# Two-layer hybrid backbone with long convolution, attention, gated recurrence and MLPs

A Trainium2 kernel in raw Bass, and a series of changes to it. Each change is traced through the code, then its result is given.

SP streams raw weight blocks into a four-slot `ring`, and most blocks hold two 128-column units. For each unit, ScalarE's `hi_unit` writes a float32r upper half into one of two weight slots and increments `wh_ready`. GpSimd's `lo_unit` then writes the remainder and increments `wl_ready`, after which TensorE's `split` lets the projection run. Each finished tile increments `acc_full`, and its consumer on ScalarE or VectorE increments `acc_free`. Each MLP runs four chunks of sixteen units, while VectorE does the residuals, the squared sums and, in the first MLP, the products on `araw`.

## The inputs

The reference program's inputs, by name, type and shape:

~~~text
x: float32 [1, 512, 1024]
c: float32 [1, 1024]
ctx: float32 [1, 256, 1024]
c_ctx: float32 [1024]
ada_w: float32 [2, 1024, 6144]
ada_b: float32 [2, 6144]
norm1_g: float32 [2, 1024]
norm2_g: float32 [2, 1024]
mlp_w1: float32 [2, 1024, 4096]
mlp_w2: float32 [2, 4096, 1024]
final_g: float32 [1024]
ev_w_in: float32 [1, 1024, 3072]
ev_w_out: float32 [1, 1024, 1024]
hy_short_w: float32 [1, 3, 1536]
hy_short_b: float32 [1, 1536]
hy_f_w1: float32 [1, 33, 64]
hy_f_b1: float32 [1, 64]
hy_f_w2: float32 [1, 64, 64]
hy_f_b2: float32 [1, 64]
hy_f_w3: float32 [1, 64, 2048]
hy_f_b3: float32 [1, 2048]
hy_f_freq: float32 [1, 64]
hy_f_decay: float32 [1, 2, 2, 512]
hy_bias: float32 [1, 2, 512]
df_lq1: float32 [1, 64]
df_lk1: float32 [1, 64]
df_lq2: float32 [1, 64]
df_lk2: float32 [1, 64]
df_subln_g: float32 [1, 128]
od_w_in: float32 [1, 1024, 2560]
od_w_out: float32 [1, 1280, 1024]
rg_conv_w: float32 [1, 4, 1280]
rg_conv_b: float32 [1, 1280]
rg_wa: float32 [1, 2, 16, 80, 80]
rg_ba: float32 [1, 2, 1280]
rg_wx: float32 [1, 2, 16, 80, 80]
rg_bx: float32 [1, 2, 1280]
rg_lam: float32 [1, 2, 1280]
~~~

## The kernel

This version passes the check below. Parts that the changes do not touch are left out, as marked.

~~~python
import math
from contextlib import ExitStack
import numpy as np
import concourse.bass as bass
from concourse import mybir
F32 = mybir.dt.float32
F32R = mybir.dt.float32r
ALU = mybir.AluOpType
ACT = mybir.ActivationFunctionType
AX = mybir.AxisListType
P = 128
D = 1024
KT = D // P
LAT, CTX = 512, 256
TOK = LAT + CTX
TT = TOK // P
LT, CT = LAT // P, CTX // P
EPS = 1e-6
CH = 512
CHT = CH // P
HEADS = 4
HD = 64
DFF = 4096
DR = 1280
RT = DR // P
RB = 80
NCHUNK = 4
WCOLS = 256
RING = 4
LAM_INIT = 0.8 - 0.6 * math.exp(-0.3 * 0)
ADA_BLOCKS = 6 * D // WCOLS
EVIN_COLS = (0, 1, 10, 11, 2, 3, 4, 5, 6, 7, 8, 9)
B_ADA0 = 0
B_EVIN = B_ADA0 + ADA_BLOCKS
B_EVOUT = B_EVIN + 12
B_MLP0 = B_EVOUT + 4
B_ODIN = B_MLP0 + 32
B_ODOUT = B_ODIN + 10
B_MLP1 = B_ODOUT + 8
BLOCKS = B_MLP1 + 32
U_EVIN = 0
U_EVOUT = U_EVIN + 24
U_MLP0 = U_EVOUT + 8
U_ODIN = U_MLP0 + 64
U_ODOUT = U_ODIN + 20
U_MLP1 = U_ODOUT + 8
ADA_PER_CHUNK = ADA_BLOCKS // NCHUNK
ADA_LOAD = (1, 4, 6, 8, 12, 14)
ADA_AFTER = (1, 3, 5, 9, 11, 13)
TILES = {}
_order = []
for _name, _n, _by in (("xt", KT, "a"), ("khat", 24, "a"), ("hyv", 4, "d"), ("v", 4, "a"), ("hyx", 8, "d"), ("qk", 8, "a"),
                       ("inv0", 4, "d"), ("inv1", 4, "d"), ("wout", KT, "d"),
                       ("mlp0", 0, "")):
    TILES[_name] = len(_order)
    _order += [_by] * _n
_order += (["a"] * 8 + ["d"] * 8) * NCHUNK
for _name, _n, _by in (("g", RT, "a"), ("x", RT, "d"), ("gates", 40, "a"), ("odout", KT, "d"), ("mlp1", 0, "")):
    TILES[_name] = len(_order)
    _order += [_by] * _n
_order += (["a"] * 8 + ["d"] * 8) * NCHUNK
TILES["out"] = len(_order)
_order += ["a"] * LT
UNIT_TILE = ([TILES["hyv"] + _j for _j in range(24)] + [TILES["wout"] + _j for _j in range(8)]
             + [TILES["mlp0"] + _j for _j in range(64)] + [TILES["g"] + _j for _j in range(20)]
             + [TILES["odout"] + _j for _j in range(8)] + [TILES["mlp1"] + _j for _j in range(64)])
LAST_UNIT = {}
for _b, _u, _n, _per in ((B_EVIN, U_EVIN, 12, 2), (B_EVOUT, U_EVOUT, 4, 2), (B_MLP0, U_MLP0, 32, 2),
                         (B_ODIN, U_ODIN, 10, 2), (B_ODOUT, U_ODOUT, 8, 1), (B_MLP1, U_MLP1, 32, 2)):
    for _j in range(_n):
        LAST_UNIT[_b + _j] = _u + _per * (_j + 1) - 1
FREED = []
_count = {"a": 0, "d": 0}
for _by in _order:
    _count[_by] += 1
    FREED.append((_by, _count[_by]))
ROWS = [
    [("ada_b0", 48), ("ada_b1", 48), ("c", 8), ("c_ctx", 8)],
    [("norm1_0", 8), ("norm1_1", 8), ("norm2_0", 8), ("norm2_1", 8), ("final", 8), ("short_w", 36), ("short_b", 12),
     ("subln", 1)],
    [("conv_w", 40), ("conv_b", 10), ("ba", 20), ("bx", 20), ("lam", 20)],
]
COL = {}
for _i, _rows in enumerate(ROWS):
    _at = 0
    for _name, _n in _rows:
        COL[_name] = (_i, _at, _n)
        _at += _n
CHUNK_T = 5
RECTS = []
PAIRS = []
for _b in range(8):
    _cuts = sorted({RB * _b, RB * (_b + 1)} | {128 * k for k in range(6) if RB * _b < 128 * k < RB * (_b + 1)})
    _parts = list(zip(_cuts[:-1], _cuts[1:]))
    for _r in _parts:
        for _c in _parts:
            RECTS.append((_b, _r[0], _r[1], _c[0], _c[1]))
            _pair = (_c[0] // 128, _r[0] // 128)
            if _pair not in PAIRS:
                PAIRS.append(_pair)
PAIRS.sort()
NP_ = len(PAIRS)
GATE_TILES = [(ch, d, m) for ch in range(2) for d in range(2) for m in range(CHUNK_T)]
GROUPS = [GATE_TILES[a:a + n] for q in range(4) for a, n in ((5 * q, 3), (5 * q + 3, 2))]
def constants():
    out = {}
    feats = []
    for n in (LAT, CTX):
        t = np.arange(n, dtype=np.float64) / n
        ang = 2.0 * np.pi * t[:, None] * np.arange(1, 17)
        feats.append(np.concatenate([t[:, None], np.cos(ang), np.sin(ang)], -1))
    out["k_feats"] = np.concatenate(feats, 0).T
    for n, s in ((LAT, "lat"), (CTX, "ctx")):
        t = np.arange(n)[:, None].astype(np.float64)
        k = np.arange(n)[None, :].astype(np.float64)
        whole = np.pi * t * (2 * k + 1) / (2 * n)
        half = np.pi * (2 * t + 1) * (2 * k + 1) / (4 * n)
        out["k_fil_" + s] = np.stack([np.cos(whole), np.sin(whole)]).reshape(2, n // P, P, n)
        out["k_con_" + s] = np.stack([np.cos(half), np.sin(half)]).reshape(2, n // P, P, n)
    out["k_negt"] = -np.concatenate([np.arange(LAT) / LAT, np.arange(CTX) / CTX]).reshape(TT, P).T
    freqs = 10000.0 ** (-np.arange(0, 32, 2) / 32.0)
# ... lines 122 to 133 left out
def backbone(nc, A, out):
    C = {n: A[n] for n in A if n.startswith("k_")}
    with ExitStack() as ctx:
        def sb(name, shape, at=ctx, dt=F32):
            return at.enter_context(nc.sbuf_tensor(name, shape, dt))
        def sem(name):
            return ctx.enter_context(nc.semaphore(name))
        XT = sb("XT", [P, KT, TOK])
# ... lines 142 to 154 left out
        acc = ctx.enter_context(nc.psum_tensor("acc", [P, 2, 1024], F32))
        M = ctx.enter_context(nc.psum_tensor("M", [P, 4, 512], F32))
        Mf = M[:, :, :].rearrange("p a b -> p (a b)")
        with ExitStack() as s:
# ... lines 159 to 174 left out
            KS = 4
            kst = sb("kst", [P, KS, CH], s)
            aacc0 = sb("aacc0", [P, 2, WCOLS], s)
            arow = sb("arow", [2, WCOLS], s)
            with ExitStack() as s2:
                xin = sb("xin", [P, TT, D], s2)
            with ExitStack() as s2:
                hsum = sb("hsum", [P, TT, CH], s2)
                hdif = sb("hdif", [P, TT, CH], s2)
        with ExitStack() as s:
            vt = sb("vt", [P, TT, CH], s)
            qk = sb("qk", [P, 8, TOK], s)
            V = sb("V", [P, TT, CH], s)
            with ExitStack() as s2:
                xn = sb("xn", [P, 2, KT, TOK], s2, F32R)
                ws_e = sb("ws_e", [P, 2, 2, KT * P], s2, F32R)
# ... lines 191 to 194 left out
            with ExitStack() as s2:
                osb = sb("osb", [P, HEADS, TOK], s2)
                E = sb("E", [P, 4, TOK], s2)
# ... lines 198 to 205 left out
        with ExitStack() as s:
# ... lines 207 to 209 left out
            KR = 2
# ... lines 211 to 213 left out
            Y = sb("Y", [P, 2, TT, CH], s)
            Z = sb("Z", [P, 4, TOK], s)
            sb("keep_stats", [P, 4 * 48], s)
            x12 = sb("x12", [P, 8, TOK], s)
        with ExitStack() as s:
            mixr = sb("mixr", [P, 2, KT, TOK], s, F32R)
            sb("keep_osb2", [P, HEADS, TOK], s)
            ws_o = sb("ws_o", [P, 2, 2, KT * P], s, F32R)
        with ExitStack() as s:
            xm = sb("xm", [P, 2, KT, TOK], s, F32R)
            hT = sb("hT", [P, 2, 8, TOK], s, F32R)
# ... lines 225 to 227 left out
        with ExitStack() as s:
            gel = sb("gel", [P, RT, LAT], s)
            xc = sb("xc", [P, RT, TOK], s)
            with ExitStack() as s2:
                xo = sb("xo", [P, 2, KT, TOK], s2, F32R)
                ws_d = sb("ws_d", [P, 2, 2, KT * P], s2, F32R)
            with ExitStack() as s2:
                WG = sb("WG", [P, 2, 2, NP_, P], s2)
# ... lines 236 to 240 left out
                hctx = sb("hctx", [P, CTX], s2)
        with ExitStack() as s:
            sb("keep_gel", [P, RT, LAT], s)
            gelr = sb("gelr", [P, 2, RT, LAT], s, F32R)
            ws_g = sb("ws_g", [P, 2, 2, RT * P], s, F32R)
        with ExitStack() as s:
            xf = sb("xf", [P, KT, LAT], s)
            ot = sb("ot", [P, 2, D], s)
        def unit_raw(u):
            b = next(b for b in sorted(LAST_UNIT) if LAST_UNIT[b] >= u)
            if B_ODOUT <= b < B_MLP1:
                return b, ring2[:, b % RING, 0:RT * P].rearrange("p (k n) -> p k n", k=RT)
            m = 1 if LAST_UNIT[b] == u else 0
            return b, ring[:, b % RING, :].rearrange("p (k n) -> p k n", k=KT)[:, :, m * P:(m + 1) * P]
        ring2 = ring
        def unit_ws(u):
            for first, w in ((U_MLP1, ws_m), (U_ODOUT, ws_g), (U_ODIN, ws_d), (U_MLP0, ws_m), (U_EVOUT, ws_o),
                             (U_EVIN, ws_e)):
                if u >= first:
                    return w
        khat = nc.dram_tensor("khat", (2, TT, P, 2, CH), F32, kind="Internal").ap()
        wgd = nc.dram_tensor("wgd", (2, P, 2, 2, NP_, P), F32, kind="Internal").ap()
        x12d = nc.dram_tensor("x12d", (8, P, TOK), F32, kind="Internal").ap()
# ... lines 264 to 367 left out
        def col(name, m=0):
            i, at, _ = COL[name]
            return cols[:, i, at + m:at + m + 1]
        def colrange(name, a, n):
            i, at, _ = COL[name]
            return cols[:, i, at + a:at + a + n]
        def stream_ready(i, k):
            return (hl_ready, 4 * i + k // 2 + 1) if k % 2 == 0 else (lo_dve, 4 * i + k // 2 + 1)
        def mix_ready(i, k):
            return (mix_lo, 4 * i + k // 2 + 1) if k % 2 == 0 else (mlo_dve, 4 * i + k // 2 + 1)
        def lat_ctx(both):
            return ((0, 0, LAT), (1, LAT, TOK)) if both else ((0, 0, LAT),)
        block = ctx.enter_context(nc.Block())
        @block.sync
        def _(sp):
# ... lines 383 to 392 left out
            def view(w, c0, n=WCOLS, k0=0, kt=KT):
                return w[k0:k0 + kt * P, c0:c0 + n].rearrange("(k p) n -> p k n", p=P)
# ... lines 395 to 449 left out
            def mlp_stream(b0, layer):
                if layer:
                    sp.wait_ge(wl_ready, U_MLP1)
                w1, w2 = A["mlp_w1"][layer], A["mlp_w2"][layer]
                w1c = w1.rearrange("(k p) (c n) -> c p k n", p=P, n=WCOLS)
                w2c = w2.rearrange("(c k p) n -> c p k n", p=P, k=KT)
                with sp.Fori(0, NCHUNK) as i:
                    for j in range(4):
                        load_block(b0 + j, w1c[bass.ds(i * 4 + j, 1)].rearrange("c p k n -> p (c k) n"), i, 16)
# ... lines 459 to 478 left out
        def _(pe):
            def claim(n, i=None, per=0):
                if n >= 2:
                    by, k = FREED[n - 2]
                    pe.wait_ge(acc_free[by], k if i is None else i * per + k)
            def arrived(b):
                pe.wait_ge(w_in[b % RING], 16 * (b // RING + 1))
            def split(u, i=None, per=0):
                pe.wait_ge(wl_ready, u + 1 if i is None else i * per + u + 1)
# ... lines 488 to 510 left out
            def sum_squares(passes, both=True):
                pe.wait_ge(sq_added, KT * passes)
                for _, a, z in lat_ctx(both):
                    last = pe.matmul(Mf[:, a:z], ones[:, :], rs[:, a:z], start=True, stop=True)
                last.then_inc(ss_full, 1)
# ... lines 516 to 581 left out
            def to_time_major(src, n0):
                for t in range(TT):
                    if t >= 2:
                        pe.wait_ge(vt_ready, n0 + t - 1)
                    for c in range(CHT):
                        last = pe.transpose(M[:, t % 2, c * P:(c + 1) * P], src[:, c, t * P:(t + 1) * P], ident[:, :])
                    last.then_inc(vt_full, 1)
            def swapped(j):
                pe.wait_ge(qk_ready, j + 1)
                if j >= 2:
                    pe.wait_ge(rope_done, j - 1)
                pe.matmul(M[:, j % 2, :], swap[:, :], qk[:, j, 0:LAT], start=True, stop=True).then_inc(swap_full, 1)
# ... lines 594 to 645 left out
            def head_squares(h):
                pe.wait_ge(osq_ready, h + 1)
                for _, a, z in lat_ctx(True):
                    last = pe.matmul(Mf[:, a:z], ones[:, :], tmpA[:, h % 2, a:z], start=True, stop=True)
                last.then_inc(oss_full, 1)
# ... lines 651 to 688 left out
            for j in range(KT):
# ... lines 690 to 692 left out
                project(n, U_EVOUT + j, mixr, ready=(lambda k: mix_ready(0, k)) if j == 0 else None
                        ).then_inc(acc_full, 1)
            def mlp(u0, n0, layer, both):
                h0 = 32 * layer
                ada = 0
                with pe.Fori(0, NCHUNK) as i:
                    for j in range(16):
                        split(u0 + j, i, 16)
                        claim(n0 + j, i, 8)
                        ready = (lambda k: (h2_ready, i * 8 + h0 + k + 1)) if j == 8 else None
                        if j == 0:
                            ready = lambda k: stream_ready(1 + 2 * layer, k)
                        project(n0 + j, u0 + j, xm if j < 8 else hT, both=both, ready=ready).then_inc(acc_full, 1)
                        if layer == 0 and j - 2 in ADA_AFTER:
                            pe.wait_ge(ada_sum, i * ADA_PER_CHUNK + ADA_BLOCKS // 2 + ada + 1)
                            ada_columns(ada, aacc1, i).then_inc(ada1_summed, 1)
                            ada += 1
            sum_squares(2)
            mlp(U_MLP0, TILES["mlp0"], 0, True)
            sum_squares(6)
            for j in range(2 * RT):
# ... lines 714 to 740 left out
            sum_squares(7, both=False)
            mlp(U_MLP1, TILES["mlp1"], 1, False)
            sum_squares(11, both=False)
            pe.wait_ge(hi_ready, 5 * KT)
# ... lines 745 to 751 left out
        def _(act):
            chain = [0]
            def link(ins):
                chain[0] += 1
                ins.then_inc(act_chain, 1)
                act.wait_ge(act_chain, chain[0])
            def full(n, i=None, per=0):
                act.wait_ge(acc_full, n + 1 if i is None else i * per + n + 1)
# ... lines 760 to 775 left out
            act.activation(lams[:, 0:2], lams[:, 0:2], ACT.Exp).then_inc(lam_exp, 1)
            def hi_unit(u, i=None, per=0):
                b, raw = unit_raw(u)
                w = unit_ws(u)
                kt = RT if w is ws_g else KT
                k = 16 * (b // RING + 1)
                act.wait_ge(w_in[b % RING], k if i is None else i * 32 + k)
                if u >= 2:
                    old = UNIT_TILE[u - 2] + 1
                    act.wait_ge(acc_full, old if i is None else i * 16 + old)
                act.activation(w[:, u % 2, 0, 0:kt * P].rearrange("p (k n) -> p k n", k=kt), raw, ACT.Copy
                               ).then_inc(wh_ready, 1)
# ... lines 788 to 812 left out
            def root(i, both=True):
                w = TOK if both else LAT
                act.wait_ge(ms_ready, i + 1)
                act.activation(rs[:, 0:w], rs[:, 0:w], ACT.Sqrt).then_inc(rms_ready, 1)
            def upper(i, dst, layer, which, both=True, final=False):
                w = TOK if both else LAT
                shift = 24 * which
                for k in range(KT):
                    act.wait_ge(xr_ready, i * KT + k + 1)
                    if final:
                        act.activation(dst[:, k, 0:w], tmpA[:, k % 2, 0:w], ACT.Copy, scale=col("final", k)
                                       ).then_inc(hi_ready, 1)
                        continue
                    for c, a, z in lat_ctx(both):
                        last = act.activation(dst[:, 0, k, a:z], tmpA[:, k % 2, a:z], ACT.Identity,
                                              scale=sc_n[:, layer, which, k, c:c + 1],
                                              bias=mods[:, layer, shift + k, c:c + 1])
                    last.then_inc(hi_ready, 1)
# ... lines 831 to 834 left out
            act.wait_ge(acc_free["a"], FREED[TILES["khat"] + 23][1])
            hi_unit(U_EVIN)
            hi_unit(U_EVIN + 1)
            upper(0, xn, 0, 0)
            def take_turned_channels(dst, n0):
                for t in range(TT):
                    act.wait_ge(vt_full, n0 + t + 1)
                    act.activation(dst[:, t, :], M[:, t % 2, :], ACT.Copy).then_inc(vt_ready, 1)
            for j in range(24):
                n = TILES["hyv"] + j
                full(n)
                if j < 4 or 8 <= j < 16:
                    tap = j if j < 4 else j - 4
                    if 8 <= j < 12:
                        act.wait_ge(vt_ready, TT)
                    if 12 <= j < 16:
                        act.wait_ge(x_out[j % 4], 16)
                    act.activation(stg[:, j % 4, :], acc[:, n % 2, 0:TOK], ACT.Identity,
                                   scale=col("short_w", 12 + tap), bias=col("short_b", tap)).then_inc(u_mid, 1)
                elif j < 8:
                    act.activation(qk[:, j - 4, :], acc[:, n % 2, 0:TOK], ACT.Copy).then_inc(acc_free["a"], 1)
                else:
                    if j == 16:
                        act.wait_ge(vt_ready, 2 * TT)
                    act.activation(qk[:, j - 16, :], acc[:, n % 2, 0:TOK], ACT.Copy).then_inc(qk_ready, 1)
                    act.wait_ge(qk_ready, j - 15)
                    act.sem_inc(acc_free["a"], 1)
                if j + 2 < 24:
                    hi_unit(U_EVIN + j + 2)
                if j == 5:
                    take_turned_channels(vt, 0)
                if j == 9:
                    take_turned_channels(V, TT)
            act.wait_ge(rope_done, 8)
            def exps(u):
                for j in range(2):
                    g = 2 * u + j
                    a = 0 if u % TT < LT else LAT
                    act.wait_ge(nmx_ready, g + 1)
                    if g >= 4:
                        act.wait_ge(a_ready, (g - 4) // 2 + 1)
                    act.activation(E[:, g % 4, a:TOK], acc[:, j, a:TOK], ACT.Exp, bias=nmx[:, g:g + 1],
                                   scale=HD ** -0.5, accum_out=sm[:, g:g + 1]).then_inc(exp_done, 1)
            def take_turned(u):
                h, t = divmod(u, TT)
                k0 = 0 if t < LT else LT
                act.wait_ge(at_full, u + 1)
                if t == 0 and h >= 1:
                    act.wait_ge(o_full, h)
                src = Mf[:, 1024 + k0 * P:1024 + TOK].rearrange("p (k q) -> p k q", q=P)
                act.activation(aT[:, k0:TT, t * P:(t + 1) * P], src, ACT.Copy).then_inc(at_ready, 1)
            def head_root(h):
                act.wait_ge(oms_ready, h + 1)
                act.activation(rs[:, :], rs[:, :], ACT.Sqrt).then_inc(orms_ready, 1)
            for u in range(HEADS * TT + 1):
                if u < HEADS * TT:
                    exps(u)
                if u >= 1:
                    take_turned(u - 1)
                    if (u - 1) % TT == TT - 1:
                        h = (u - 1) // TT
                        act.wait_ge(o_full, h + 1)
                        act.activation(osb[:, h, :], Mf[:, 0:TOK], ACT.Copy).then_inc(o_copied, 1)
                        act.wait_ge(o_copied, h + 1)
                        act.activation(tmpA[:, h % 2, :], osb[:, h, :], ACT.Square).then_inc(osq_ready, 1)
                if u > TT and u % TT == 2:
                    head_root(u // TT - 1)
            head_root(HEADS - 1)
            take_turned_channels(vt, 2 * TT)
            act.wait_ge(acc_full, TILES["inv1"] + 4)
            for k in range(HEADS):
                act.wait_ge(acc_free["d"], FREED[TILES["inv1"] + k][1])
                act.activation(mixr[:, 0, k, :], Z[:, k, :], ACT.Copy).then_inc(mix_hi, 1)
            act.wait_ge(on_ready, HEADS)
            for k in range(HEADS):
                act.activation(mixr[:, 0, 4 + k, :], osb[:, k, :], ACT.Copy).then_inc(mix_hi, 1)
            for j in range(KT):
                hi_unit(U_EVOUT + j)
            def mlp(n0, r0, both):
                w = TOK if both else LAT
                u0 = U_MLP0 if both else U_MLP1
                with act.Fori(0, NCHUNK) as i:
                    hi_unit(u0, i)
                    hi_unit(u0 + 1, i)
                    for j in range(8):
                        full(n0 + j, i, 16)
                        if j >= 2:
                            act.wait_ge(h2_ready, i * 8 + r0 + j - 1)
                        act.activation(tmpA[:, j % 2, 0:w], acc[:, (n0 + j) % 2, 0:w], ACT.Relu).then_inc(rl_ready, 1)
                        act.wait_ge(rl_ready, i * 8 + r0 + j + 1)
                        act.sem_inc(acc_free["a"], 1)
                        act.activation(hT[:, 0, j, 0:w], tmpA[:, j % 2, 0:w], ACT.Square).then_inc(h_ready, 1)
                        hi_unit(u0 + j + 2, i)
                    for j in range(10, 16):
                        hi_unit(u0 + j, i)
            root(1)
            upper(1, xm, 0, 1)
            mlp(TILES["mlp0"], 0, True)
            hi_unit(U_ODIN)
            hi_unit(U_ODIN + 1)
            root(2)
            act.wait_ge(mod_ready, 2)
            upper(2, xo, 1, 0)
            for j in range(2 * RT):
                n = TILES["g"] + j
                full(n)
                if j < RT:
                    act.activation(gel[:, j, :], acc[:, n % 2, 0:LAT], ACT.Gelu_apprx_tanh
                                   ).then_inc(acc_free["a"], 1)
                else:
                    act.activation(xc[:, j - RT, :], acc[:, n % 2, 0:TOK], ACT.Identity,
                                   scale=col("conv_w", RT + j), bias=col("conv_b", j - RT)).then_inc(u_mid, 1)
                if j + 2 < 2 * RT:
                    hi_unit(U_ODIN + j + 2)
            n = TILES["gates"]
            for group in GROUPS:
                for ch, d, m in group:
                    x = GATE_TILES.index((ch, d, m))
                    v = d * RT + CHUNK_T * ch + m
                    if x >= CHUNK_T:
                        act.wait_ge(hh_ready, x - CHUNK_T + 1)
                    for dst, bias in ((Rg, 0), (Ig, 1)):
                        full(n)
                        act.activation(dst[:, x % CHUNK_T, :], acc[:, n % 2, 0:TOK], ACT.Tanh, scale=0.5,
                                       bias=gbias[:, bias, v:v + 1]).then_inc(acc_free["a"], 1)
                        n += 1
                    act.wait_ge(acc_free["a"], FREED[n - 1][1])
                    r = Rg[:, x % CHUNK_T, :]
                    act.activation(Tg[:, x % CHUNK_T, :], r, ACT.Tanh, scale=spl[:, 6, v:v + 1],
                                   bias=spl[:, 6, v:v + 1]).then_inc(tg_ready, 1)
                    if x >= 2:
                        act.wait_ge(bsq_ready, x - 1)
                    act.activation(a2[:, x % 2, :], r, ACT.Exp, scale=spl[:, 7, v:v + 1], bias=spl[:, 7, v:v + 1]
                                   ).then_inc(sig_ready, 1)
                    act.activation(r, r, ACT.Exp, scale=spl[:, 5, v:v + 1], bias=spl[:, 5, v:v + 1]
                                   ).then_inc(a_gate, 1)
                for ch, d, m in group:
                    x = GATE_TILES.index((ch, d, m))
                    act.wait_ge(bsq_ready, x + 1)
                    act.activation(Tg[:, x % CHUNK_T, :], Tg[:, x % CHUNK_T, :], ACT.Sqrt, scale=0.25
                                   ).then_inc(b_root, 1)
            for k in range(RT):
                act.wait_ge(hh_ready, 4 * CHUNK_T)
                act.wait_ge(yo_ready, RT)
                act.activation(gelr[:, 0, k, :], gel[:, k, :], ACT.Copy).then_inc(mix_hi, 1)
            for j in range(KT):
                hi_unit(U_ODOUT + j)
            root(3, both=False)
            upper(3, xm, 1, 1, both=False)
            mlp(TILES["mlp1"], 32, False)
            root(4, both=False)
            upper(4, xf, 1, 0, both=False, final=True)
            for t in range(LT):
                n = TILES["out"] + t
                full(n)
                if t >= 2:
                    act.wait_ge(ot_sent[t % 2], 16 * (t // 2))
                act.activation(ot[:, t % 2, :], acc[:, n % 2, :], ACT.Copy).then_inc(out_ready, 1)
                act.wait_ge(out_ready, t + 1)
                act.sem_inc(acc_free["a"], 1)
        @block.vector
        def _(dve):
            chain = [0]
            def link(ins):
                chain[0] += 1
                ins.then_inc(dve_chain, 1)
                dve.wait_ge(dve_chain, chain[0])
            def full(n, i=None, per=0):
                dve.wait_ge(acc_full, n + 1 if i is None else i * per + n + 1)
            dve.memset(ones[:, :], 1.0)
            dve.memset(h2aug[64:65, :], 1.0).then_inc(ones_set, 1)
            dve.wait_ge(cols_t, 1)
            for i in range(3):
                n = sum(x[1] for x in ROWS[i])
                last = dve.tensor_copy(cols[:, i, 0:n], M[:, 0, i * P:i * P + n])
            last.then_inc(cols_ready, 1)
            dve.wait_ge(cols_ready, 1)
            def squares(p, k, both=True, i=None):
                w = TOK if both else LAT
                def at(value, per):
                    return value if i is None else i * per + value
                if k == 0:
                    if p:
                        dve.wait_ge(sq_added, at(8 * p, 8))
                    dve.tensor_tensor(rs[:, 0:w], XT[:, 0, 0:w], XT[:, 0, 0:w], ALU.mult).then_inc(sq_added, 1)
                else:
                    dve.tensor_tensor(tmpB[:, k % 2, 0:w], XT[:, k, 0:w], XT[:, k, 0:w], ALU.mult).then_inc(sq_mul, 1)
                    dve.wait_ge(sq_mul, at(7 * p + k, 7))
                    dve.wait_ge(sq_added, at(8 * p + k, 8))
                    dve.tensor_tensor(rs[:, 0:w], rs[:, 0:w], tmpB[:, k % 2, 0:w], ALU.add).then_inc(sq_added, 1)
            def root(i, both=True):
                w = TOK if both else LAT
                dve.wait_ge(ss_full, i + 1)
                dve.tensor_scalar(rs[:, 0:w], Mf[:, 0:w], 1.0 / D, EPS, ALU.mult, ALU.add).then_inc(ms_ready, 1)
                dve.wait_ge(rms_ready, i + 1)
                link(dve.reciprocal(rs[:, 0:w], rs[:, 0:w]))
            for k in range(KT):
                dve.wait_ge(acc_free["a"], FREED[TILES["xt"] + k][1])
                squares(0, k)
            MAGIC = 1.5 * 2.0 ** 23
            C1 = 6.28125
            C2 = float(np.float32(np.round((2 * math.pi - C1) * 2 ** 21) / 2 ** 21))
            C3 = float(np.float32(2 * math.pi - C1 - C2))
            PI = float(np.nextafter(np.float32(math.pi), np.float32(0)))
            dve.wait_ge(ld_fil, 16 * 13)
            link(dve.scalar_tensor_tensor(decay[:, :], decay[:, :], -1.0, decay[:, :], ALU.mult, ALU.max))
            for i in range(2):
                dve.wait_ge(hid_mm, i + 1)
                if i == 1:
                    dve.wait_ge(hid_act, 1)
                x, kk = hid[:, 1, :], hid[:, 2, :]
                link(dve.tensor_scalar(x, Mf[0:64, 0:TOK], fvec[:, i:i + 1], fvec[:, 2:3], ALU.add, ALU.mult))
                link(dve.tensor_scalar(kk, x, 1.0 / (2 * math.pi), MAGIC, ALU.mult, ALU.add))
                link(dve.tensor_scalar(kk, kk, MAGIC, None, ALU.subtract))
                for cc in (C1, C2, C3):
                    link(dve.scalar_tensor_tensor(x, kk, -cc, x, ALU.mult, ALU.add))
                dve.tensor_scalar(x, x, PI, -PI, ALU.min, ALU.max).then_inc(hid_arg, 1)
            root(0)
            lam = colrange("lam", 0, 20)
            dve.scalar_tensor_tensor(spl[:, 0, :], lam, -1.0, lam, ALU.mult, ALU.max).then_inc(sp_in, 1)
            dve.wait_ge(sp_exp, 1)
            link(dve.tensor_scalar(spl[:, 2, :], spl[:, 1, :], 2.0, None, ALU.add))
# ... lines 1057 to 1129 left out
            def lower(i, k, dst, both):
                w = TOK if both else LAT
                dve.wait_ge(hi_ready, i * KT + k + 1)
                dve.tensor_tensor(dst[:, 1, k, 0:w], tmpB[:, k % 2, 0:w], dst[:, 0, k, 0:w].bitcast(F32),
                                  ALU.subtract).then_inc(lo_dve, 1)
# ... lines 1135 to 1154 left out
            def i_full(i):
                return i * KT
# ... lines 1157 to 1186 left out
            def head_mean(h):
                dve.wait_ge(oss_full, h + 1)
                if h >= 1:
                    dve.wait_ge(on_ready, h)
                dve.tensor_scalar(rs[:, :], Mf[:, 0:TOK], 1.0 / P, EPS, ALU.mult, ALU.add).then_inc(oms_ready, 1)
            def head_norm(h):
                dve.wait_ge(orms_ready, h + 1)
                link(dve.reciprocal(rs[:, :], rs[:, :]))
                link(dve.tensor_tensor(osb[:, h, :], osb[:, h, :], rs[:, :], ALU.mult))
                dve.tensor_scalar(osb[:, h, :], osb[:, h, :], lams[:, 3:4], None, ALU.mult).then_inc(on_ready, 1)
# ... lines 1197 to 1250 left out
            def mlp(n0, layer, both):
                by, k = FREED[n0 - 1]
                w = TOK if both else LAT
                h0 = 32 * layer
                with dve.Fori(0, NCHUNK) as i:
                    dve.wait_ge(acc_free["d"], i * 8 + k)
                    ada = 0
                    for j in range(16):
                        if j < 8:
                            dve.wait_ge(rl_ready, i * 8 + h0 + j + 1)
                            dve.wait_ge(*stream_ready(1 + 2 * layer, KT - 2))
                            dve.wait_ge(*stream_ready(1 + 2 * layer, KT - 1))
                            dve.wait_ge(sq_added, i * 8 + 8 * (7 if layer else 2))
                            dve.wait_ge(h_ready, i * 8 + h0 + j + 1)
                            step = i * 16 + 2 * j + 1 + hsteps[0]
                            dve.tensor_tensor(tmpB[:, j % 2, 0:w], tmpA[:, j % 2, 0:w], tmpA[:, j % 2, 0:w], ALU.mult
                                              ).then_inc(h_steps, 1)
                            dve.wait_ge(h_steps, step)
                            dve.tensor_tensor(hT[:, 1, j, 0:w], tmpB[:, j % 2, 0:w],
                                              hT[:, 0, j, 0:w].bitcast(F32), ALU.subtract).then_inc(h2_ready, 1)
                            dve.wait_ge(h2_ready, i * 8 + h0 + j + 1)
                            dve.sem_inc(h_steps, 1)
                        else:
                            residual(n0 + j, j - 8, layer, 40, both, i)
                            dve.wait_ge(acc_free["d"], i * 8 + FREED[n0 + j][1])
                            squares(7 if layer else 2, j - 8, both, i)
                        if layer == 0 and j in ADA_AFTER:
                            dve.wait_ge(ada_in, i * (16 * ADA_PER_CHUNK) + 16 * (ada + 1))
                            if ada >= 1:
                                dve.wait_ge(ada1_summed, i * ADA_PER_CHUNK + ada)
                            else:
                                dve.wait_ge(ada1_summed, i * ADA_PER_CHUNK)
                            base = ada * (KT - 1)
                            def step(ins, k, i=i, base=base):
                                ins.then_inc(ada_steps, 1)
                                dve.wait_ge(ada_steps, i * (ADA_PER_CHUNK * (KT - 1)) + base + k + 1)
                            ada_products(araw[:, :], aacc1, step, ada_sum)
                            dve.wait_ge(ada_sum, i * ADA_PER_CHUNK + ADA_BLOCKS // 2 + ada + 1)
                            dve.sem_inc(ada_used[0], 1)
                            ada += 1
                hsteps[0] += 64
            def mix_lower(i, k, src, dst):
                dve.wait_ge(mix_hi, 8 * i + k + 1)
                dve.tensor_tensor(dst[:, 1, k, :], src, dst[:, 0, k, :].bitcast(F32), ALU.subtract
                                  ).then_inc(mlo_dve, 1)
# ... lines 1296 to 1333 left out
                                               hctx[:, CTX - 1:CTX], ALU.mult, ALU.add).then_inc(hh_ready, 1)
                        dve.wait_ge(hh_ready, x + 1)
                    else:
                        link(dve.tensor_tensor_scan(hctx[:, ::-1], Rg[:, s, LAT:TOK][:, ::-1],
                                                    Ig[:, s, LAT:TOK][:, ::-1], 0.0, ALU.mult, ALU.add))
                        link(dve.tensor_tensor_scan(Tg[:, s, 0:LAT][:, ::-1], Rg[:, s, 0:LAT][:, ::-1],
                                                    Ig[:, s, 0:LAT][:, ::-1], hctx[:, 0:1], ALU.mult, ALU.add))
                        dve.tensor_tensor(hs[:, m, :], hs[:, m, :], Tg[:, s, 0:LAT], ALU.add).then_inc(hh_ready, 1)
                        dve.wait_ge(hh_ready, x + 1)
                        dve.tensor_tensor(gel[:, t, :], gel[:, t, :], hs[:, m, :], ALU.mult).then_inc(yo_ready, 1)
                        dve.wait_ge(yo_ready, CHUNK_T * ch + m + 1)
            for k in range(1, RT, 2):
                mix_lower(1, k, gel[:, k, :], gelr)
            for m in range(KT):
                residual(TILES["odout"] + m, m, 1, 16, False)
                dve.wait_ge(acc_free["d"], FREED[TILES["odout"] + m][1])
                squares(6, m, both=False)
            root(3, both=False)
            dve.wait_ge(acc_full, TILES["odout"] + KT)
            stream(3, xm, 1, 1, both=False)
            mlp(TILES["mlp1"], 1, False)
            root(4, both=False)
            stream(4, xf, 1, 0, both=False, final=True)
        @block.gpsimd
        def _(pool):
            def lo_unit(u, i=None):
                _, raw = unit_raw(u)
                w = unit_ws(u)
                kt = RT if w is ws_g else KT
                pool.wait_ge(wh_ready, u + 1 if i is None else i * 16 + u + 1)
                hi = w[:, u % 2, 0, 0:kt * P].rearrange("p (k n) -> p k n", k=kt)
                lo = w[:, u % 2, 1, 0:kt * P].rearrange("p (k n) -> p k n", k=kt)
                pool.tensor_tensor(lo, raw, hi.bitcast(F32), ALU.subtract).then_inc(wl_ready, 1)
            def lo_stream(i, dst, both=True):
                w = TOK if both else LAT
                for k in range(0, KT, 2):
                    pool.wait_ge(hi_ready, i * KT + k + 1)
                    pool.wait_ge(y_full, i * KT + k + 1)
                    pool.tensor_tensor(dst[:, 1, k, 0:w], tmpB[:, k % 2, 0:w], dst[:, 0, k, 0:w].bitcast(F32),
                                       ALU.subtract).then_inc(hl_ready, 1)
            for n in range(24):
                o, r = divmod(n, 12)
                f, part = divmod(r, 2)
                pool.wait_ge(kst_ready, n + 1)
                pool.dma_start(khat[o, f, :, part, :], kst[:, n % KS, :]).then_inc(kst_out[n % KS], 16)
            lo_unit(U_EVIN)
            lo_unit(U_EVIN + 1)
            lo_stream(0, xn)
            for j in range(2, 24):
                lo_unit(U_EVIN + j)
            pool.wait_ge(acc_full, TILES["qk"] + 8)
            pool.wait_ge(rope_done, 8)
            pool.memset(zero[:, :], 0.0).then_inc(wg_zero, 1)
            pool.wait_ge(wg_zero, 1)
            for ch in range(2):
                pool.dma_start(wgd[ch].rearrange("p d g n c -> p (d g n c)").rearrange("p (a b) -> p a b", a=4),
                               zero[:, :].rearrange("p (a b) -> p a b", a=1).broadcast_to([P, 4, NP_ * P])
                               ).then_inc(wg_built, 16)
            pool.wait_ge(wg_built, 32)
            for ch in range(2):
                for g, w in enumerate((A["rg_wa"], A["rg_wx"])):
                    for b, r0, r1, c0, c1 in RECTS:
                        p = PAIRS.index((c0 // P, r0 // P))
                        src = w[0, :, 8 * ch + b, r0 - RB * b:r1 - RB * b, c0 - RB * b:c1 - RB * b]
                        dst = wgd[ch, r0 % P:r0 % P + r1 - r0, :, g, p, c0 % P:c0 % P + c1 - c0]
                        pool.dma_start(dst, src.rearrange("d r c -> r d c")).then_inc(wg_built, 16)
            for k in range(0, KT, 2):
                pool.wait_ge(mix_hi, k + 1)
                src = Z[:, k, :] if k < 4 else osb[:, k - 4, :]
                pool.tensor_tensor(mixr[:, 1, k, :], src, mixr[:, 0, k, :].bitcast(F32), ALU.subtract
                                   ).then_inc(mix_lo, 1)
            for j in range(KT):
                lo_unit(U_EVOUT + j)
            lo_stream(1, xm)
            adas = A["ada_w"][1].rearrange("(k p) (c n) -> c p k n", p=P, n=WCOLS)
            with pool.Fori(0, NCHUNK) as i:
                for j in range(16):
                    lo_unit(U_MLP0 + j, i)
                    if j in ADA_LOAD:
                        x = ADA_LOAD.index(j)
                        pool.wait_ge(ada_used[0], i * ADA_PER_CHUNK + ADA_BLOCKS // 2 + x)
                        pool.dma_start(araw[:, :].rearrange("p (k n) -> p k n", k=KT),
                                       adas[bass.ds(i * ADA_PER_CHUNK + x, 1)].rearrange("c p k n -> p (c k) n")
                                       ).then_inc(ada_in, 16)
            pool.wait_ge(wl_ready, U_ODIN)
            pool.wait_ge(acc_full, TILES["g"])
            pool.wait_ge(ada_used[0], NCHUNK * ADA_PER_CHUNK + ADA_BLOCKS // 2)
            lo_unit(U_ODIN)
            lo_unit(U_ODIN + 1)
            lo_stream(2, xo)
            for j in range(2, 2 * RT):
                lo_unit(U_ODIN + j)
            for k in range(0, RT, 2):
                pool.wait_ge(mix_hi, KT + k + 1)
                pool.tensor_tensor(gelr[:, 1, k, :], gel[:, k, :], gelr[:, 0, k, :].bitcast(F32), ALU.subtract
                                   ).then_inc(mix_lo, 1)
            for j in range(KT):
                lo_unit(U_ODOUT + j)
            lo_stream(3, xm, both=False)
            with pool.Fori(0, NCHUNK) as i:
                for j in range(16):
                    lo_unit(U_MLP1 + j, i)
_OUT = (1, LAT, D)
def kernel(**inputs):
    import concourse.bacc as _bacc
    from concourse.bass_utils import run_bass_kernel_spmd as _run
    nc = _bacc.Bacc("TRN2", target_bir_lowering=False, num_devices=1)
    arrays, aps = {}, {}
    for name, a in {**inputs, **constants()}.items():
        a = np.ascontiguousarray(a)
        arrays[f"in_{name}"] = a
        aps[name] = nc.dram_tensor(f"in_{name}", a.shape, mybir.dt.from_np(a.dtype), kind="ExternalInput").ap()
    out = nc.dram_tensor("out_0", _OUT, F32, kind="ExternalOutput").ap()
    backbone(nc, aps, out)
    r = _run(nc, [arrays], core_ids=[0])
    return r.results[0]["out_0"]
~~~

## The check

Each version is built for the chip and then run in the instruction-level simulator with its race detector on. The run must end, and the outputs must be finite and agree with the reference within bounds. A version can fail by a data race (a PSUM bank conflict among them), a semaphore race, a deadlock, NaN or inf, wrong values, a read of memory that it has not written, or a refusal by the build. The simulator fills memory that was never written with NaN and refuses most reads of bytes that still belong to an earlier tile.

## Change 1, to the kernel above

~~~diff
--- before.py
+++ after.py
@@ -45,7 +45,7 @@
 U_ODOUT = U_ODIN + 20
 U_MLP1 = U_ODOUT + 8
 ADA_PER_CHUNK = ADA_BLOCKS // NCHUNK
-ADA_LOAD = (1, 4, 6, 8, 12, 14)
+ADA_LOAD = (2, 4, 6, 8, 12, 14)
 ADA_AFTER = (1, 3, 5, 9, 11, 13)
 TILES = {}
 _order = []
@@ -979,6 +979,8 @@
                 act.activation(gelr[:, 0, k, :], gel[:, k, :], ACT.Copy).then_inc(mix_hi, 1)
             for j in range(KT):
                 hi_unit(U_ODOUT + j)
+            hi_unit(U_MLP1)
+            hi_unit(U_MLP1 + 1)
             root(3, both=False)
             upper(3, xm, 1, 1, both=False)
             mlp(TILES["mlp1"], 32, False)
@@ -1429,10 +1431,14 @@
                                    ).then_inc(mix_lo, 1)
             for j in range(KT):
                 lo_unit(U_ODOUT + j)
+            lo_unit(U_MLP1)
+            lo_unit(U_MLP1 + 1)
             lo_stream(3, xm, both=False)
-            with pool.Fori(0, NCHUNK) as i:
-                for j in range(16):
+            with pool.Fori(0, NCHUNK - 1) as i:
+                for j in range(2, 18):
                     lo_unit(U_MLP1 + j, i)
+            for j in range(2, 16):
+                lo_unit(U_MLP1 + j, NCHUNK - 1)
 _OUT = (1, LAT, D)
 def kernel(**inputs):
     import concourse.bacc as _bacc
~~~

The change moves the first `ADA_LOAD` entry from 1 to 2, adds ScalarE splits of `U_MLP1` and `U_MLP1 + 1` before `root(3, both=False)`, and has GpSimd take those two units before `lo_stream(3, xm, both=False)`, then two units ahead per chunk. Two things are to be checked: whether each `wh_ready` count that `lo_unit` awaits marks that unit's own upper half, and whether every `ada_in` wait can be met.

`U_MLP1` is 124. The new pair raises `wh_ready` to 125 and 126, which GpSimd's two hoisted calls await. `mlp` still opens trip 0 with `hi_unit(u0, i)` and `hi_unit(u0 + 1, i)`, so units 124 and 125 are split twice. The later counts are therefore two off: `lo_unit` of unit 126 awaits 127, which the repeat of 124 supplies.

For `ada_in`, `hi_unit` of `u0 + 2` stands on ScalarE before the second `Relu` of the chunk, and VectorE awaits that through `rl_ready` ahead of its wait at `j == 1`. The load can be issued, so this place holds.

The ring breaks first. Unit 124 lies in block 90, slot 2, and its repeated read awaits `w_in[2]` at 16 * 23 = 368. Without the repeat, both halves of units 124 and 125 exist and `wl_ready` reaches 126, `LAST_UNIT[90] + 1`. By unit counts block 90 is spent, and block 94, the first `w2` block, goes into slot 2. A wait for 368 also passes at 384, so the read races that load. The false count 127 appears only after this read.

Verdict: it fails with a data race.

Result: the version failed with a data race.

~~~text
RaceCondition: Single-core race (core 0)
READ(ring) without proper synchronization with prior op WRITE(ring) that updates w_in2 to 384, but this READ only waited on w_in2 >= 368. The prior op is SDMA packets on HWDGE queue of SP (qSPDynamicHW) engines 0,1,2,3,4,5,6,7,8,9,10,11,12,13,14,15 (#159 on engine 0).
Prior Instruction I-410 :  SP DMACopy out=[dt.float32@ring_set+4096:[[8192, 128], [256, 8], [1, 256]], R64[SP_bcreg0_lo:SP_bcreg0_hi]] in=[dt.float32@in_mlp_w2_set:R[SP_tmp_408][[1024, 128], [131072, 8], [1, 256]], R64[SP_bcreg0_lo:SP_bcreg0_hi]] queue=qSPDynamicHW mode=Copy oob_is_err=True cce_op=AluOpType.bypass single_packet=False ant_dge_precooked=True  update:S[w_in2]+=16
[cut]
~~~

## Change 2, to the kernel above

This one passes the check and is taken as given; a later change starts from it.

~~~diff
--- before.py
+++ after.py
@@ -45,7 +45,7 @@
 U_ODOUT = U_ODIN + 20
 U_MLP1 = U_ODOUT + 8
 ADA_PER_CHUNK = ADA_BLOCKS // NCHUNK
-ADA_LOAD = (1, 4, 6, 8, 12, 14)
+ADA_LOAD = (2, 4, 6, 8, 12, 14)
 ADA_AFTER = (1, 3, 5, 9, 11, 13)
 TILES = {}
 _order = []
@@ -913,9 +913,7 @@
             def mlp(n0, r0, both):
                 w = TOK if both else LAT
                 u0 = U_MLP0 if both else U_MLP1
-                with act.Fori(0, NCHUNK) as i:
-                    hi_unit(u0, i)
-                    hi_unit(u0 + 1, i)
+                def chunk(i):
                     for j in range(8):
                         full(n0 + j, i, 16)
                         if j >= 2:
@@ -927,6 +925,13 @@
                         hi_unit(u0 + j + 2, i)
                     for j in range(10, 16):
                         hi_unit(u0 + j, i)
+                with act.Fori(0, NCHUNK - 1) as i:
+                    chunk(i)
+                    hi_unit(u0 + 16, i)
+                    hi_unit(u0 + 17, i)
+                chunk(NCHUNK - 1)
+            hi_unit(U_MLP0)
+            hi_unit(U_MLP0 + 1)
             root(1)
             upper(1, xm, 0, 1)
             mlp(TILES["mlp0"], 0, True)
@@ -979,6 +984,8 @@
                 act.activation(gelr[:, 0, k, :], gel[:, k, :], ACT.Copy).then_inc(mix_hi, 1)
             for j in range(KT):
                 hi_unit(U_ODOUT + j)
+            hi_unit(U_MLP1)
+            hi_unit(U_MLP1 + 1)
             root(3, both=False)
             upper(3, xm, 1, 1, both=False)
             mlp(TILES["mlp1"], 32, False)
@@ -1404,10 +1411,12 @@
                                    ).then_inc(mix_lo, 1)
             for j in range(KT):
                 lo_unit(U_EVOUT + j)
+            lo_unit(U_MLP0)
+            lo_unit(U_MLP0 + 1)
             lo_stream(1, xm)
             adas = A["ada_w"][1].rearrange("(k p) (c n) -> c p k n", p=P, n=WCOLS)
-            with pool.Fori(0, NCHUNK) as i:
-                for j in range(16):
+            def mlp0_units(i, to):
+                for j in range(2, to):
                     lo_unit(U_MLP0 + j, i)
                     if j in ADA_LOAD:
                         x = ADA_LOAD.index(j)
@@ -1415,6 +1424,9 @@
                         pool.dma_start(araw[:, :].rearrange("p (k n) -> p k n", k=KT),
                                        adas[bass.ds(i * ADA_PER_CHUNK + x, 1)].rearrange("c p k n -> p (c k) n")
                                        ).then_inc(ada_in, 16)
+            with pool.Fori(0, NCHUNK - 1) as i:
+                mlp0_units(i, 18)
+            mlp0_units(NCHUNK - 1, 16)
             pool.wait_ge(wl_ready, U_ODIN)
             pool.wait_ge(acc_full, TILES["g"])
             pool.wait_ge(ada_used[0], NCHUNK * ADA_PER_CHUNK + ADA_BLOCKS // 2)
@@ -1429,10 +1441,14 @@
                                    ).then_inc(mix_lo, 1)
             for j in range(KT):
                 lo_unit(U_ODOUT + j)
+            lo_unit(U_MLP1)
+            lo_unit(U_MLP1 + 1)
             lo_stream(3, xm, both=False)
-            with pool.Fori(0, NCHUNK) as i:
-                for j in range(16):
+            with pool.Fori(0, NCHUNK - 1) as i:
+                for j in range(2, 18):
                     lo_unit(U_MLP1 + j, i)
+            for j in range(2, 16):
+                lo_unit(U_MLP1 + j, NCHUNK - 1)
 _OUT = (1, LAT, D)
 def kernel(**inputs):
     import concourse.bacc as _bacc
~~~

## Change 3, on top of change 2

~~~diff
--- before.py
+++ after.py
@@ -1441,14 +1441,10 @@
                                    ).then_inc(mix_lo, 1)
             for j in range(KT):
                 lo_unit(U_ODOUT + j)
-            lo_unit(U_MLP1)
-            lo_unit(U_MLP1 + 1)
             lo_stream(3, xm, both=False)
-            with pool.Fori(0, NCHUNK - 1) as i:
-                for j in range(2, 18):
+            with pool.Fori(0, NCHUNK) as i:
+                for j in range(16):
                     lo_unit(U_MLP1 + j, i)
-            for j in range(2, 16):
-                lo_unit(U_MLP1 + j, NCHUNK - 1)
 _OUT = (1, LAT, D)
 def kernel(**inputs):
     import concourse.bacc as _bacc
~~~

The change returns GpSimd's second MLP to running `lo_stream(3, xm, both=False)` first and then all sixteen `lo_unit` calls per chunk, while ScalarE keeps its hoisted splits. Two things are to be checked: whether `lo_stream` can finish without any `wl_ready` increment from `U_MLP1` onward, and whether the `wh_ready` counts awaited by `lo_unit` still match the order of ScalarE's `hi_unit` calls.

`lo_stream(3, xm, both=False)` awaits `hi_ready` and `y_full`. `hi_ready` comes from `upper`, and ahead of that ScalarE has `hi_unit(U_MLP1)` and `hi_unit(U_MLP1 + 1)`. These need seven and eight `odout` tiles and block 90, which holds both units and whose load follows `sp.wait_ge(wl_ready, U_MLP1)`, a wait for 124. GpSimd's eight `lo_unit(U_ODOUT + j)` calls, units 116 to 123, reach 124 before the stream begins. ScalarE gets to `root(3, both=False)` and `upper` without any increment from unit 124, so the stream can finish.

ScalarE's order is 124, 125, then 126 to 139 in `chunk(i)`, then 140 and 141, so unit n always raises `wh_ready` to n + 1. GpSimd awaits `i * 16 + u + 1`; at `j` 0 of trip 1 this is 141, which unit 140 supplies in the same `ws_m` slot. The later start loses no half: unit 126 is split only after the first `mlp1` tile, which `split` holds until `wl_ready` is 125, when GpSimd has finished reading slot 0. The counts match.

Verdict: it passes the check.

Result: the version passed the check.

## Change 4, to the kernel above

~~~diff
--- before.py
+++ after.py
@@ -45,7 +45,7 @@
 U_ODOUT = U_ODIN + 20
 U_MLP1 = U_ODOUT + 8
 ADA_PER_CHUNK = ADA_BLOCKS // NCHUNK
-ADA_LOAD = (1, 4, 6, 8, 12, 14)
+ADA_LOAD = (2, 4, 6, 8, 12, 14)
 ADA_AFTER = (1, 3, 5, 9, 11, 13)
 TILES = {}
 _order = []
~~~

The change moves the first `ADA_LOAD` entry from 1 to 2, so GpSimd issues each chunk's first `araw` load after `lo_unit(U_MLP0 + 2, i)`. Two things are to be checked: whether VectorE's `ada_in` wait at `j == 1` can be met without GpSimd first needing work that VectorE does later, and whether the `ada_used[0]` wait still keeps the load off `araw` until its previous contents have been read.

At `j == 1` VectorE first awaits `rl_ready` and `h_ready` at `i * 8 + 2`, then `ada_in` at 96i + 16. The load behind that count now follows `lo_unit(U_MLP0 + j, i)` for `j` 2, which awaits `wh_ready` at 16i + 35. ScalarE raises this in its own `j` 0 step, with `hi_unit(u0 + j + 2, i)` after the first `Square`. That call needs the chunk's first tile and no VectorE work of `j` 1. It also stands before the second `Relu`, which VectorE has already awaited; the Trainium skill, under "PSUM — Partial Sum Buffer", calls ScalarE's queue strict FIFO. GpSimd can reach the load, and no circle forms.

`ADA_LOAD.index(2)` is 0, so the guard remains `ada_used[0]` at 6i + 12 and the slice remains 6i. In `mlp`, VectorE increments `ada_used[0]` only after `ada_products(araw[:, :], aacc1, step, ada_sum)` and its wait on `ada_sum`. From the second chunk on, the guard needs the previous chunk's sixth increment, at `j == 13`, so the earlier contents of `araw` have been read. Each chunk still makes six loads, 96 counts.

Verdict: it passes the check.

Result: the version passed the check.
